# A change to a kernel

A Trainium2 kernel in Tile for eight cores. Each change is traced through the code before it is run; then its result is given, and at the end why.

## The inputs

From the reference program:

~~~python
D_MODEL = 1024
BATCH = 1
SEQ = 1024
DEPTH = 1
EPS = 1e-6
A_WIDTH = 768
A_GROUPS = 4
A_GROUP_DIM = A_WIDTH // A_GROUPS
CHUNK = 128
B_PATTERNS = ((128, 1), (512, 4), (2048, 16))
B_GROUPS = len(B_PATTERNS)
B_HEADS_PER_GROUP = 4
B_HEADS = B_GROUPS * B_HEADS_PER_GROUP
B_HEAD_DIM = 64
B_QKV_WIDTH = B_HEADS * B_HEAD_DIM
B_OUT_WIDTH = B_HEADS_PER_GROUP * B_HEAD_DIM
BLOCK = 128
MEM_LEN = 256
M_HEADS = 4
M_HEAD_DIM = 128
M_WIDTH = M_HEADS * M_HEAD_DIM
N_BRANCHES = 3
REL_BUCKETS = 32
REL_MAX_DISTANCE = 2048
IN_SIZES = (A_WIDTH, A_WIDTH, A_WIDTH,
            B_QKV_WIDTH, B_QKV_WIDTH, B_QKV_WIDTH, B_OUT_WIDTH,
            M_WIDTH, M_WIDTH,
            N_BRANCHES * D_MODEL)
IN_TOTAL = sum(IN_SIZES)
kernel_name = "hybrid_sgu_dilated_memory_block"
_first_inputs = setup_float32
_narrow_inputs = setup_float32
~~~

The reference program's inputs, by name, type and shape, before any split over the cores:

~~~text
x: bfloat16 [1, 1024, 1024]
mem: bfloat16 [1, 256, 1024]
norm_w: bfloat16 [1024]
w_in: bfloat16 [1024, 8960]
gate_b: bfloat16 [3, 1024]
a_v_norm_w: bfloat16 [768]
a_v_norm_b: bfloat16 [768]
a_spatial_w: bfloat16 [4, 128, 128]
a_spatial_b: bfloat16 [4, 128]
b_q_norm_w: bfloat16 [64]
b_k_norm_w: bfloat16 [64]
rel_bias: bfloat16 [32, 12]
mem_norm_w: bfloat16 [1024]
m_w_kv: bfloat16 [1024, 1024]
m_q_norm_w: bfloat16 [128]
m_k_norm_w: bfloat16 [128]
proj_a: bfloat16 [768, 1024]
proj_b: bfloat16 [256, 1024]
proj_m: bfloat16 [512, 1024]
w_out: bfloat16 [1024, 1024]
~~~

## The kernel

This version passes the check below.

~~~python
import math
import ml_dtypes
import numpy as np
import concourse.bass as bass
from concourse import mybir
from concourse.libnrt import (
    TRN2_NUM_CORES_PER_NODE,
    PhysicalAddress,
    get_dma_mask_from_physical,
    logical_to_physical_core_id,
)
from concourse.kernels.custom_comms.operand import DstId, remote_transfer
BF = mybir.dt.bfloat16
F32 = mybir.dt.float32
ACT = mybir.ActivationFunctionType
ALU = mybir.AluOpType
AX = mybir.AxisListType
GROUPS = [list(range(8))]
EPS = 1e-6
NEG = -1e30
LW = 384
def input_shard_spec():
    t = ("core_a", "core_b")
    return {
        "x": (None, t, None),
        "gate_b": (None, "hbm"),
        "a_v_norm_w": ("hbm",),
        "a_v_norm_b": ("hbm",),
        "a_spatial_w": ("hbm", None, None),
        "a_spatial_b": ("hbm", None),
        "m_w_kv": (None, ("core_a", "core_b", "hbm")),
        "proj_a": (None, "hbm"),
        "proj_b": (None, "hbm"),
        "proj_m": (None, "hbm"),
        "w_out": (None, "hbm"),
    }
def bucket_of(dist):
    d = np.asarray(dist)
    df = np.maximum(d, 1).astype(np.float32)
    large = 16 + (
        np.log(df / np.float32(16)).astype(np.float32) / np.float32(math.log(2048 / 16)) * np.float32(16)
    ).astype(np.int32)
    return np.where(d < 16, d, np.minimum(large, 31))
def bias_onehot():
    oh = np.zeros((33, 3, LW), np.float32)
    for i in range(LW):
        diff = 255 - i
        for kind in range(3):
            ok = diff >= 0 and (diff <= 128 if kind < 2 else diff % 4 == 0)
            if ok:
                oh[int(bucket_of(diff * (1 if kind == 0 else 4))), kind, i] = 1.0
            else:
                oh[32, kind, i] = NEG
    return oh.reshape(33, 3 * LW).astype(ml_dtypes.bfloat16)
def const_table():
    ident = np.eye(128, dtype=np.float32)
    bd = np.kron(np.eye(2), np.ones((64, 64))).astype(np.float32)
    perm = np.zeros((2, 2, 128, 128), np.float32)
    for n in range(2):
        for p in range(128):
            tok = 128 * n + p
            r, i = tok % 4, tok // 4
            perm[n, r // 2, p, (r % 2) * 64 + i] = 1.0
    e = np.zeros((128, 3, 128), np.float32)
    e[0, 0, :] = 1
    e[0, 1, :64] = 1
    e[32, 1, 64:] = 1
    e[32, 2, :] = 1
    causal = (np.arange(128)[:, None] <= np.arange(128)[None, :]).astype(np.float32)
    cols = [ident, bd, np.ones((128, 128), np.float32), causal]
    cols += [perm[n, t] for n in range(2) for t in range(2)]
    cols += [e.reshape(128, 384), ident[::-1]]
    return np.concatenate(cols, 1).astype(ml_dtypes.bfloat16)
def halo_mask():
    m = np.zeros((8, 128, 3), np.float32)
    m[0:4, :, 0] = math.sqrt(128.0)
    m[4:8, :, 1] = 1.0
    m[0:2, :, 2] = NEG
    return m
def assign(masks, n):
    taken, out = 0, [0] * len(masks)
    for i in sorted(range(len(masks)), key=lambda i: bin(masks[i]).count("1")):
        eng = [e for e in range(16) if (masks[i] & ~taken) >> e & 1][:n]
        assert len(eng) == n
        for e in eng:
            out[i] |= 1 << e
        taken |= out[i]
    return out
class Sender:
    def __init__(self, tc, cc):
        self.tc, self.cc = tc, cc
    def __call__(self, *sends):
        for arm in self.tc.SwitchCoreId([mybir.EngineType.Pool], n=4 * TRN2_NUM_CORES_PER_NODE):
            r = arm.logical % 8
            base = arm.logical - r
            for sem, plan, n_eng, *local in sends:
                if plan is None:
                    self.cc.wait_inc(sem, 32, acquire_for_writing=n_eng, block_collective=True)
                    continue
                todo = plan(r)
                if len(todo[0]) == 4:
                    sem = todo[0][3]
                    todo = [todo[0][:3]]
                phys = [logical_to_physical_core_id(base + d, arm.node_id_4, trn_type="TRN2") for d, _, _ in todo]
                engs = assign([get_dma_mask_from_physical(arm.pa.phys, p) for p in phys], n_eng)
                pas = [PhysicalAddress.from_phys(p) for p in phys]
                if len(todo) == 1:
                    self.cc.remote_dma(
                        todo[0][1], todo[0][2], remote_sem=sem, pid=pas[0].pnc, routing_id=pas[0].rid,
                        dma_engine_mask=engs[0], local_sem=local[0] if local else None,
                    )
                else:
                    self.cc.remote_dma_fused([
                        remote_transfer(
                            dst_ids=[DstId(rid=pa.rid, pnc=pa.pnc)], dma_engine_mask=m, remote_sem=sem.sem,
                            src=src, dst=dst,
                        )
                        for pa, m, (_, dst, src) in zip(pas, engs, todo)
                    ])
def kernel(tc, ins, outs):
    nc = tc.nc
    consts = nc.inline_tensor(const_table(), name="const_tab")
    oh_d = nc.inline_tensor(bias_onehot(), name="bias_oh")
    hm_d = nc.inline_tensor(halo_mask(), name="halo_tab")
    with (
        tc.sbuf_pool(name="sb", bufs=1) as sb,
        tc.sbuf_pool(name="wk", bufs=2) as wk,
        tc.psum_pool(name="pm", bufs=4) as pm,
        tc.psum_pool(name="pb", bufs=2) as pb,
        tc.tile_pool(name="dr", bufs=1, space=bass.MemoryType.DRAM) as dr,
    ):
        def T(shape, dt=BF, name=None, tag=None):
            return sb.tile(shape, dt, name=name, tag=tag or name)
        R = {
            "KV": T([128, 4, 256], name="rKV"),
            "ST": T([128, 4], F32, name="rST"),
            "A": T([128, 4, 6, 64], name="rA"),
            "H": T([128, 2, 128], name="rH"),
            "O": T([128, 2, 3, 160], name="rO"),
            "YA": T([128, 3, 256], name="rYA"),
            "YBM": T([128, 3, 256], name="rYBM"),
            "M": T([128, 2, 4, 128], name="rM"),
            "Out": T([128, 2, 2, 8, 256], name="rOut"),
        }
        with tc.collective(replica_groups=GROUPS, shared_outs=[t[:] for t in R.values()], sems=15) as cc:
            with tc.manual_schedule():
                body(tc, nc, ins, outs[0], consts, oh_d, hm_d, wk, pm, pb, dr, T, cc, R)
def body(tc, nc, ins, out, consts, oh_d, hm_d, wk, pm, pb, dr, T, cc, R):
    send = Sender(tc, cc)
    V, A, P, G, S = nc.vector, nc.scalar, nc.tensor, nc.gpsimd, nc.sync
    sems = iter(cc.sems)
    w_in = ins["w_in"]
    rKV, rST, rA, rH, rO, rYA, rYBM, rM, rOut = (
        R[k] for k in ("KV", "ST", "A", "H", "O", "YA", "YBM", "M", "Out"))
    def psum(shape, dt=F32):
        return pm.tile(shape, dt, name="mm")
    def mm(o, l, r, start, stop):
        P.matmul(o, lhsT=l, rhs=r, start=start, stop=stop)
    big = []
    def load(dst, src, depth=3):
        ld = S.dma_start(out=dst, in_=src)
        if len(big) >= depth:
            tc.add_manual_dep(
                ld.ins, big[-depth].ins.name,
                mybir.DependencyInfo(mybir.DependencyClass.Sync, mybir.DependencyReason.DATA), reason="in flight")
        big.append(ld)
    A.preload_act_table_set("natural_log_exp_and_others")
    warm = T([128, 256], name="warm")
    V.memset(warm[:], 0.0)
    x_sb = T([128, 2, 1024], name="x_sb", tag="tA")
    for n, eng in ((0, S), (1, A)):
        eng.dma_start(out=x_sb[:, n], in_=ins["x"][0, n * 128:(n + 1) * 128, :])
    ct = T([128, 1536], name="ct")
    A.dma_start(out=ct[:, 0:128], in_=consts[:, 0:128])
    prx = T([8, 128], name="prx")
    A.dma_start(out=prx[:], in_=ins["norm_w"].rearrange("(k p) -> k p", p=128))
    pid = nc.partition_id()
    c = pid & 1
    wq12 = T([128, 8, 3, 256], name="wq12", tag="tD")
    def load12(kind):
        load(wq12[:, :, kind, :],
             w_in[:, bass.ds(2560 + kind * 768 + c * 256, 256)].rearrange("(k p) n -> p k n", p=128))
    wq0 = T([128, 8, 3, 128], name="wq0", tag="tE")
    def load0(kind):
        load(wq0[:, :, kind, :],
             w_in[:, bass.ds(2304 + kind * 768 + c * 128, 128)].rearrange("(k p) n -> p k n", p=128))
    load12(0)
    load12(1)
    S.dma_start(out=ct[:, 128:384], in_=consts[:, 128:384])
    load12(2)
    prm = T([4, 128], name="prm")
    for i, nm in ((0, "b_q_norm_w"), (1, "b_k_norm_w")):
        src = ins[nm][:]
        S.dma_start(out=prm[i:i + 1, :],
                    in_=bass.AP(tensor=src.tensor, offset=src.offset, ap=[[0, 1], [0, 2], [1, 64]]))
    load0(0)
    S.dma_start(out=prm[2:3, :], in_=ins["m_q_norm_w"].rearrange("(k p) -> k p", p=128))
    S.dma_start(out=prm[3:4, :], in_=ins["m_k_norm_w"].rearrange("(k p) -> k p", p=128))
    load0(1)
    rb = T([33, 6], name="rb")
    V.memset(rb[32:33], 1.0)
    S.dma_start(out=rb[0:32, 0:2], in_=ins["rel_bias"][:, bass.ds(c * 2, 2)])
    S.dma_start(out=rb[0:32, 2:6], in_=ins["rel_bias"][:, bass.ds(4 + c * 4, 4)])
    load0(2)
    oh = T([33, 2, LW], name="oh")
    S.dma_start(out=oh[:, 0], in_=oh_d[:, 0:LW])
    S.dma_start(out=oh[:, 1], in_=oh_d[:, bass.ds((c + 1) * LW, LW)])
    def wload(name, col, n, pieces=1, hook=None):
        t = T([128, 8, n], name=name)
        kk = 8 // pieces
        for i in range(pieces):
            load(t[:, i * kk:(i + 1) * kk],
                 w_in[i * kk * 128:(i + 1) * kk * 128, bass.ds(col, n)].rearrange("(k p) n -> p k n", p=128))
            if hook and i == 0:
                hook()
        return t
    w_mq = wload("w_mq", 4864 + c * 256, 256)
    cs = T([128, 3], F32, name="cs")
    S.dma_start(out=cs[:], in_=hm_d[bass.ds(pid, 1)].rearrange("a p k -> p (a k)"))
    isk, hm = cs[:, 0:2], cs[:, 2:3]
    mem_sb = T([128, 2, 1024], name="mem_sb", tag="tB")
    load(mem_sb[:], ins["mem"][0].rearrange("(n p) d -> p n d", p=128))
    memw = T([128, 8], name="memw")
    S.dma_start(out=memw[:], in_=ins["mem_norm_w"].rearrange("(p j) -> p j", j=8))
    wkv = T([128, 8, 128], name="wkv")
    load(wkv[:], ins["m_w_kv"].rearrange("(p j) n -> p j n", j=8))
    ld = dr.tile([6, LW], BF, name="ld")
    bt = T([128, 6, 256], name="bt")
    lb0 = T([2, LW], name="lb0")
    lb1 = T([4, LW], name="lb1")
    mh = T([128, 2], F32, name="mh")
    V.memset(mh[:], -0.5)
    epb = T([128, 3], F32, name="epb")
    V.memset(epb[:, 0:1], 64 * EPS)
    V.memset(epb[:, 1:2], 128 * EPS)
    V.memset(epb[:, 2:3], EPS)
    ident = ct[:, 0:128]
    bdiag = ct[:, 128:256]
    ones = ct[:, 256:384]
    causal = ct[:, 384:512]
    perm = [[ct[:, 512 + (n * 2 + t) * 128:640 + (n * 2 + t) * 128] for t in range(2)] for n in range(2)]
    flip = ct[:, 1408:1536]
    erow = [ct[:, 1024 + f * 128:1152 + f * 128] for f in range(3)]
    qp0 = T([128, 2, 256], name="qp0")
    qp12 = T([128, 2, 2, 256], name="qp12")
    vv = T([128, 2, 512], name="vv")
    va = T([128, 7, 2, 66], name="va")
    def keep_warm(n):
        wps = pb.tile([128, 256], F32, name="sp")
        for i in range(n):
            mm(wps[:], warm[:, 0:128], warm[:], True, True)
    keep_warm(11)
    def squares(src, n, ss):
        junk = wk.tile([128, 1024], BF, name="junk")
        V.scalar_tensor_tensor(junk[:, 0:512], src[:, n, 0:512], 1.0 / 1024, src[:, n, 0:512], op0=ALU.mult,
                               op1=ALU.mult, accum_out=ss[:, n, 0:1])
        A.activation(junk[:, 512:1024], src[:, n, 512:1024], ACT.Square, scale=1.0 / 32, accum_out=ss[:, n, 1:2])
        V.tensor_scalar(ss[:, n, 0:1], ss[:, n, 0:1], EPS, None, op0=ALU.add)
    def row_rstd(n, ss):
        A.activation(ss[:, n, 0:1], ss[:, n, 1:2], ACT.Ln, bias=ss[:, n, 0:1])
        A.activation(ss[:, n, 0:1], ss[:, n, 0:1], ACT.Exp, scale=-0.5)
    def row_diag(n, ss, dg):
        V.tensor_scalar(dg[:, n], ident, ss[:, n, 0:1], None, op0=ALU.mult)
    hT = T([128, 8, 256], name="hT")
    xss = T([128, 2, 2], F32, name="xss")
    dgx = T([128, 2, 128], name="dgx")
    pt = T([128, 8], F32, name="pt")
    def x_T(n):
        for kk in range(2):
            tp = pm.tile([128, 4, 128], F32, name="mm")
            for k4 in range(4):
                k = kk * 4 + k4
                mm(tp[:, k4], x_sb[:, n, k * 128:(k + 1) * 128], dgx[:, n], True, True)
            cut = 4 if kk == 0 else 0 if n == 0 else 2
            for k4 in range(cut, 4):
                k = kk * 4 + k4
                A.activation(hT[:, k, n * 128:(n + 1) * 128], tp[:, k4], ACT.Copy, scale=pt[:, k:k + 1])
            if cut:
                V.tensor_tensor(
                    hT[:, kk * 4:kk * 4 + cut, n * 128:(n + 1) * 128], tp[:, 0:cut],
                    pt[:, kk * 4:kk * 4 + cut].unsqueeze(2).to_broadcast([128, cut, 128]), op=ALU.mult)
    pp = pb.tile([128, 8], BF, name="tp")
    P.transpose(pp[:], prx[:], ident[0:8, 0:8])
    squares(x_sb, 0, xss)
    row_rstd(0, xss)
    squares(x_sb, 1, xss)
    row_diag(0, xss, dgx)
    row_rstd(1, xss)
    V.tensor_copy(pt[:], pp[:])
    x_T(0)
    row_diag(1, xss, dgx)
    x_T(1)
    keep_warm(6)
    for t in (qp0, qp12, vv):
        G.memset(t[:], 0.0)
    G.memset(va[:], 1.0)
    pn = T([128, 4], F32, name="pn")
    wkm = T([128, 1], F32, name="wkm")
    def head_params():
        pp = pb.tile([128, 4], BF, name="tp")
        P.transpose(pp[:], prm[:], ident[0:4, 0:4])
        V.tensor_copy(pn[:], pp[:])
        V.tensor_scalar(pn[:, 1:2], pn[:, 1:2], 8.0, None, op0=ALU.mult)
    def projT_steps(ps, w, col):
        for k in range(8):
            mm(ps, w[:, k, col * 128:(col + 1) * 128], hT[:, k], k == 0, k == 7)
            if k == 3:
                yield
    def projT(ps, w, col):
        for _ in projT_steps(ps, w, col):
            pass
    def rnorm(src, mat, eb, width):
        sq = wk.tile([128, 512], BF, name="sq")
        A.activation(sq[:, 0:width], src, ACT.Square)
        def rest():
            ssp = pb.tile([128, width], F32, name="sp")
            mm(ssp[:], mat, sq[:, 0:width], True, True)
            rr = wk.tile([128, 512], F32, name="rr")
            A.activation(rr[:, 0:width], ssp[:], ACT.Ln, bias=epb[:, eb:eb + 1])
            A.activation(rr[:, 0:width], rr[:, 0:width], ACT.Exp, scale=-0.5)
            return rr[:, 0:width]
        return rest
    sA = T([128, 4, 6, 64], name="sA")
    def to_sA(kind, ps, wcol, rr):
        for hp in range(2):
            V.scalar_tensor_tensor(
                sA[:, :, kind * 2 + hp, :], ps[:, hp].rearrange("p (i r) -> p r i", r=4), wcol,
                rr[:, hp * 256:(hp + 1) * 256].rearrange("p (i r) -> p r i", r=4), op0=ALU.mult, op1=ALU.mult)
    pq = []
    rest = []
    for kind in range(3):
        ps = psum([128, 2, 256])
        for hp in range(2):
            for k in range(8):
                mm(ps[:, hp], wq12[:, k, kind, hp * 128:(hp + 1) * 128], hT[:, k], k == 0, k == 7)
        pq.append(ps)
        if kind == 1:
            head_params()
        if kind > 0:
            to_sA(kind - 1, pq[kind - 1], pn[:, 0:1] if kind == 1 else pn[:, 1:2], rest[kind - 1]())
        if kind < 2:
            rest.append(rnorm(ps[:].rearrange("p a b -> p (a b)"), bdiag, 0, 512))
    A.activation(sA[:, :, 4, :], pq[2][:, 0].rearrange("p (i r) -> p r i", r=4), ACT.Copy)
    V.tensor_copy(sA[:, :, 5, :], pq[2][:, 1].rearrange("p (i r) -> p r i", r=4))
    s = next(sems)
    send((s, lambda r: [(2 * t + r % 2, rA[:, r // 2], sA[:, t]) for t in range(4)], 4))
    cc.wait_inc(s, 16, acquire=[rA[:]])
    lp0 = pb.tile([2, LW], F32, name="tp")
    mm(lp0[:], rb[:, 0:2], oh[:, 0], True, True)
    V.tensor_copy(lb0[:], lp0[:])
    lp1 = pb.tile([4, LW], F32, name="tp")
    mm(lp1[:], rb[:, 2:6], oh[:, 1], True, True)
    A.activation(lb1[:], lp1[:], ACT.Copy)
    def lb_store():
        S.dma_start(out=ld[0:2], in_=lb0[:])
        S.dma_start(out=ld[2:6], in_=lb1[:])
    w_av = wload("w_av", 768 + c * 384, 384, 2)
    w_au = wload("w_au", 0 + c * 384, 384, 2, lb_store)
    S.dma_start(out=ct[:, 384:1536], in_=consts[:, 384:1536])
    base = ld[0, :]
    S.dma_start(out=bt[:], in_=bass.AP(tensor=base.tensor, offset=base.offset, ap=[[1, 128], [LW, 6], [1, 256]]))
    prg = T([12, 128], name="prg")
    S.dma_start(out=prg[:], in_=ins["gate_b"].rearrange("b (m p) -> (b m) p", p=128))
    sw = T([128, 2, 128], name="sw")
    S.dma_start(out=sw[:], in_=ins["a_spatial_w"].rearrange("g t s -> t g s"))
    bs = T([128, 128], name="bs")
    G.memset(bs[:], 0.0)
    S.dma_start(out=bs[0:1, :], in_=ins["a_spatial_b"][0:1, :])
    S.dma_start(out=bs[32:33, :], in_=ins["a_spatial_b"][1:2, :])
    lnw = T([128, 384], name="lnw")
    lnb = T([128, 384], name="lnb")
    S.dma_start(out=lnw[:], in_=ins["a_v_norm_w"][:].partition_broadcast(128))
    S.dma_start(out=lnb[:], in_=ins["a_v_norm_b"][:].partition_broadcast(128))
    w_az = wload("w_az", 1536 + c * 384, 384, 2)
    w_bz = wload("w_bz", 4608 + c * 128, 128)
    w_mz = wload("w_mz", 5376 + c * 256, 256)
    w_g = [wload("w_g%d" % b, 5888 + b * 1024 + c * 512, 512, 2) for b in range(3)]
    def pload(t, src, kt):
        rows = kt // 2 * 128
        for half in range(2):
            off = (c if half == 0 else 1 - c) * rows
            load(t[:, half], src[bass.ds(off, rows), :].rearrange("(k p) n -> p k n", p=128))
        return t
    late = T([128, 8, 512], name="late_w", tag="tD")
    late2 = T([128, 3, 2, 512], name="late2_w", tag="tE")
    pa_w = pload(T([128, 2, 3, 512], name="pa_w"), ins["proj_a"], 6)
    pm_w = pload(late2[:, 0:2].rearrange("p a k n -> p a k n"), ins["proj_m"], 4)
    pb_w = pload(late2[:, 2:3].rearrange("p a (b k) n -> p (a b) k n", k=1), ins["proj_b"], 2)
    wo_w = pload(late[:].rearrange("p (a k) n -> p a k n", a=2), ins["w_out"], 8)
    xres = T([128, 2, 512], name="xres", tag="tA")
    load(xres[:], ins["x"][0, :, bass.ds(c * 512, 512)].rearrange("(n p) d -> p n d", p=128))
    mss = T([128, 2, 2], F32, name="mss")
    dgm = T([128, 2, 128], name="dgm")
    for n in range(2):
        squares(mem_sb, n, mss)
    k0 = T([128, 2, 2, 128], name="k0")
    ps = psum([128, 2, 256])
    for kind in range(2):
        for k in range(8):
            mm(ps[:, kind], wq0[:, k, kind, :], hT[:, k], k == 0, k == 7)
    rest0 = rnorm(ps[:].rearrange("p a b -> p (a b)"), bdiag, 0, 512)
    pv = psum([128, 256])
    for k in range(8):
        mm(pv[:], wq0[:, k, 2, :], hT[:, k], k == 0, k == 7)
    for n in range(2):
        row_rstd(n, mss)
        row_diag(n, mss, dgm)
    V.tensor_scalar(wkm[:], pn[:, 3:4], isk[:, 0:1], None, op0=ALU.mult)
    G.tensor_tensor(wkv[:], wkv[:], memw[:].unsqueeze(2).to_broadcast([128, 8, 128]), op=ALU.mult)
    psm = psum([128, 512])
    for h in range(2):
        projT(psm[:, h * 256:(h + 1) * 256], w_mq, h)
    restm = rnorm(psm[:], ones, 1, 512)
    memT = T([128, 8, 256], name="memT")
    def mem_T(n):
        mv_ = mem_sb[:, n].rearrange("p (q j) -> p j q", j=8)
        for kk in range(2):
            tp = pb.tile([128, 4, 128], F32, name="tp")
            for k4 in range(4):
                mm(tp[:, k4], mv_[:, kk * 4 + k4], dgm[:, n], True, True)
            dst = memT[:, kk * 4:kk * 4 + 4, n * 128:(n + 1) * 128]
            if kk:
                A.activation(dst, tp[:], ACT.Copy)
            else:
                V.tensor_copy(dst, tp[:])
    mem_T(0)
    mqT = T([128, 2, 256], name="mqT")
    V.scalar_tensor_tensor(mqT[:].rearrange("p a b -> p (a b)"), psm[:], pn[:, 2:3], restm(), op0=ALU.mult, op1=ALU.mult)
    mem_T(1)
    rr = rest0().rearrange("p (a b) -> p a b", a=2)
    A.activation(k0[:, :, 1, :], pv[:].rearrange("p (n t) -> p n t", n=2), ACT.Copy)
    V.scalar_tensor_tensor(
        k0[:, :, 0, :], ps[:, 1].rearrange("p (n t) -> p n t", n=2), pn[:, 1:2],
        rr[:, 1].rearrange("p (n t) -> p n t", n=2), op0=ALU.mult, op1=ALU.mult)
    for h in range(2):
        sl = slice(h * 64, h * 64 + 64)
        V.scalar_tensor_tensor(qp0[sl, h], ps[sl, 0], pn[sl, 0:1], rr[sl, 0], op0=ALU.mult, op1=ALU.mult)
    s = next(sems)
    send((s, lambda r: [((r + 2) % 8, rH[:], k0[:, 1])], 8))
    cc.wait_inc(s, 8, acquire=[rH[:]])
    gv = T([128, 2, 384], F32, name="gv")
    st = T([128, 4], F32, name="st")
    def proj_av(n):
        ps = psum([128, 384])
        for k in range(8):
            mm(ps[:], hT[:, k, n * 128:(n + 1) * 128], w_av[:, k], k == 0, k == 7)
        return ps
    for g in range(2):
        for h in range(2):
            sl = slice(h * 64, h * 64 + 64)
            V.tensor_copy(qp12[sl, g, h].rearrange("p (t i) -> p t i", t=4), rA[sl, :, g, :])
    vp = T([128, 2, 256], name="vp")
    for g in range(2):
        V.tensor_copy(vp[:, g].rearrange("p (t i) -> p t i", t=4), rA[:, :, 4 + g, :])
    bh = T([128, 2, 256], name="bh")
    def v_tiles(srcs, slot0):
        n = len(srcs)
        tp = pb.tile([128, n, 128], BF, name="tp")
        for i, s in enumerate(srcs):
            P.transpose(tp[:, i], s, ident)
        V.tensor_copy(va[:, slot0:slot0 + n, :, 0:64], tp[:].rearrange("p n (h d) -> p n h d", h=2))
    swT = T([128, 2, 128], name="swT")
    mv = T([128, 2, 2, 128], name="mv")
    gb = T([128, 12], F32, name="gb")
    def prep_b():
        v_tiles([vp[:, g, n * 128:(n + 1) * 128] for g in range(2) for n in range(2)], 3)
    def prep_0():
        V.tensor_scalar(bh[:, :, 0:128], bt[:, 0:2, 0:128], hm, None, op0=ALU.add)
        V.tensor_copy(bh[:, :, 128:256], bt[:, 0:2, 128:256])
        v_tiles([rH[:, 1], k0[:, 0, 1], k0[:, 1, 1]], 0)
    def prep_a():
        tp = pb.tile([128, 2, 128], BF, name="tp")
        for g in range(2):
            P.transpose(tp[:, g], sw[:, g], ident)
        V.tensor_tensor(swT[:], tp[:], causal.unsqueeze(1).to_broadcast([128, 2, 128]), op=ALU.mult)
        tp = pb.tile([128, 12], BF, name="tp")
        P.transpose(tp[:], prg[:], ident[0:12, 0:12])
        V.tensor_scalar(gb[:], tp[:], 0.5, None, op0=ALU.mult)
    def prep_m():
        tp = pb.tile([128, 2, 2, 128], BF, name="tp")
        for kt in range(2):
            for h in range(2):
                P.transpose(tp[:, kt, h], rKV[:, 2 + h, kt * 128:(kt + 1) * 128], ident)
        V.tensor_copy(mv[:], tp[:])
    pav = [proj_av(0)]
    kvp = psum([128, 256])
    for k in range(8):
        mm(kvp[:], wkv[:, k], memT[:, k], k == 0, k == 7)
    restk = rnorm(kvp[:], ones, 1, 256)
    pav.append(proj_av(1))
    sKV = T([128, 256], name="sKV")
    rr = restk()
    V.tensor_scalar(rr, rr, wkm[:], isk[:, 1:2], op0=ALU.mult, op1=ALU.add)
    V.tensor_tensor(sKV[:], kvp[:], rr, op=ALU.mult)
    s = next(sems)
    send((s, lambda r: [(2 * t + (r % 4) // 2, rKV[:, (r // 4) * 2 + r % 2], sKV[:]) for t in range(4)], 4))
    cc.wait_inc(s, 16, acquire=[rKV[:]])
    for n in range(2):
        A.activation(gv[:, n], pav[n][:], ACT.Gelu, accum_out=st[:, n:n + 1])
    uT = T([128, 3, 256], name="uT")
    ps = psum([128, 2, 256])
    projT(ps[:, 0], w_au, 0)
    prep_b()
    projT(ps[:, 1], w_au, 1)
    A.activation(uT[:, 0:2], ps[:], ACT.Gelu)
    prep_a()
    for n in range(2):
        junk = wk.tile([128, 1024], BF, name="junk")
        V.scalar_tensor_tensor(junk[:, 0:384], gv[:, n], 1.0, gv[:, n], op0=ALU.mult, op1=ALU.mult, accum_out=st[:, 2 + n:3 + n])
    s = next(sems)
    send((s, lambda r: [(r ^ 1, rST[:], st[:])], 16))
    cc.wait_inc(s, 16, acquire=[rST[:]])
    ps = psum([128, 256])
    projT(ps[:], w_au, 2)
    A.activation(uT[:, 2], ps[:], ACT.Gelu)
    A.preload_act_table_set("exp_and_others")
    def layer_norm():
        mom = T([128, 4], F32, name="mom")
        V.tensor_tensor(mom[:], st[:], rST[:], op=ALU.add)
        V.tensor_scalar(mom[:], mom[:], 1.0 / 768, None, op0=ALU.mult)
        var = T([128, 2], F32, name="var")
        V.scalar_tensor_tensor(var[:], mom[:, 0:2], -1.0, mom[:, 0:2], op0=ALU.mult, op1=ALU.mult)
        V.tensor_tensor(var[:], var[:], mom[:, 2:4], op=ALU.add)
        V.tensor_scalar(var[:], var[:], 0.0, EPS, op0=ALU.max, op1=ALU.add)
        G.tensor_tensor(var[:], var[:], mh[:], op=ALU.pow)
        yield
        for n in range(2):
            vn = wk.tile([128, 384], F32, name="vn")
            V.tensor_scalar(vn[:], gv[:, n], mom[:, n:n + 1], var[:, n:n + 1], op0=ALU.subtract, op1=ALU.mult)
            G.tensor_tensor(vn[:], vn[:], lnw[:], op=ALU.mult)
            for g in range(2):
                G.tensor_tensor(
                    vv[:, n, g * 320:g * 320 + 192], vn[:, g * 192:(g + 1) * 192], lnb[:, g * 192:(g + 1) * 192],
                    op=ALU.add)
            yield
    def unit(qs, ks, bias, vslots, dst):
        nk = len(ks)
        w = 128 * nk
        sp = pb.tile([128, 2, w], F32, name="sp")
        for h in range(2):
            for i, kx in enumerate(ks):
                mm(sp[:, h, i * 128:(i + 1) * 128], qs[h], kx, i == 0, False)
            mm(sp[:, h], flip, bias[h], False, True)
        V.reduce_max(dst[:, :, 65], sp[:], axis=AX.X, negate=True)
        nm = wk.tile([128, 2], F32, name="nm")
        V.tensor_copy(nm[:], dst[:, :, 65])
        pe = wk.tile([128, 2, w], BF, name="pe")
        for h in range(2):
            A.activation(pe[:, h], sp[:, h], ACT.Exp, bias=nm[:, h:h + 1])
        yield
        yield
        tp = pb.tile([128, 2, nk, 128], BF, name="tp")
        for h in range(2):
            for i in range(nk):
                P.transpose(tp[:, h, i], pe[:, h, i * 128:(i + 1) * 128], ident)
        pT = wk.tile([128, 2, nk, 128], BF, name="pT")
        V.tensor_copy(pT[:], tp[:])
        yield
        op = pb.tile([128, 2, 65], F32, name="sp")
        for h in range(2):
            for i in range(nk):
                mm(op[:, h], pT[:, h, i], va[:, vslots[i], h, 0:65], i == 0, i == nk - 1)
        V.tensor_copy(dst[:, :, 0:65], op[:])
        yield
    oS = T([128, 2, 2, 2, 66], name="oS")
    o0 = T([128, 2, 2, 66], name="o0")
    pTm = T([128, 2, 2, 2, 128], name="pTm")
    def unit12(g, n):
        return unit([qp12[:, g, h, n * 128:(n + 1) * 128] for h in range(2)],
                    [rA[:, 2 * i:2 * i + 2, 2 + g, :] for i in range(n + 1)],
                    [bt[:, 2 + 2 * g + h, 0 if n else 128:256] for h in range(2)],
                    [3 + g * 2 + i for i in range(n + 1)], oS[:, n, g])
    def unit0(n):
        return unit([qp0[:, h, n * 128:(n + 1) * 128] for h in range(2)],
                    [rH[:, 0] if n == 0 else k0[:, 0, 0], k0[:, n, 0]],
                    [(bh if n == 0 else bt)[:, h] for h in range(2)], [n, n + 1], o0[:, n])
    def unitM(n):
        sp = pb.tile([128, 2, 256], F32, name="sp")
        for h in range(2):
            mm(sp[:, h], mqT[:, h, n * 128:(n + 1) * 128], rKV[:, h], True, True)
        nm = wk.tile([128, 2], F32, name="nm")
        V.reduce_max(nm[:], sp[:], axis=AX.X, negate=True)
        pe = wk.tile([128, 2, 256], BF, name="pe")
        ll = wk.tile([128, 2], F32, name="ll")
        for h in range(2):
            A.activation(pe[:, h], sp[:, h], ACT.Exp, bias=nm[:, h:h + 1], accum_out=ll[:, h:h + 1])
        yield
        V.reciprocal(ll[:], ll[:])
        for h in range(2):
            V.tensor_scalar(pe[:, h], pe[:, h], ll[:, h:h + 1], None, op0=ALU.mult)
        yield
        tp = pb.tile([128, 2, 2, 128], BF, name="tp")
        for h in range(2):
            for i in range(2):
                P.transpose(tp[:, h, i], pe[:, h, i * 128:(i + 1) * 128], ident)
        V.tensor_copy(pTm[:, :, :, n, :], tp[:])
        yield
        yield
    Z = {}
    pending = []
    thg = T([128, 3, 4, 256], name="thg")
    uz = T([128, 3, 256], name="uz")
    yA = T([128, 3, 256], name="yA")
    yBM = T([128, 3, 256], name="yBM")
    yB, yM, rYB, rYM = yBM[:, 0:1], yBM[:, 1:3], rYBM[:, 0:1], rYBM[:, 1:3]
    def zpair(name, jobs):
        ps = psum([128, 2, 256])
        for j, (w, col) in enumerate(jobs):
            yield from projT_steps(ps[:, j], w, col)
            if j == 0:
                yield
        th = wk.tile([128, 2, 256], BF, name="th")
        A.activation(th[:], ps[:], ACT.Tanh, scale=0.5)
        Z[name] = T([128, 2, 256], name=name)
        def finish():
            V.scalar_tensor_tensor(Z[name][:], th[:], 1.0, ps[:], op0=ALU.add, op1=ALU.mult)
            if name == "z01":
                G.tensor_tensor(uz[:, 0:2], uT[:, 0:2], Z[name][:], op=ALU.mult)
            if name == "z2b":
                G.tensor_tensor(uz[:, 2], uT[:, 2], Z[name][:, 0], op=ALU.mult)
        pending.append(finish)
        yield
    def gate(b, n):
        ps = psum([128, 4, 128])
        for m in range(4):
            for k in range(8):
                mm(ps[:, m], w_g[b][:, k, m * 128:(m + 1) * 128], hT[:, k, n * 128:(n + 1) * 128], k == 0, k == 7)
            if m < 3:
                yield
        for m in range(4):
            A.activation(thg[:, b, m, n * 128:(n + 1) * 128], ps[:, m], ACT.Tanh, scale=0.5,
                         bias=gb[:, b * 4 + m:b * 4 + m + 1])
        yield
    mg = [T([128, 4, 128], name="mg%d" % n) for n in range(2)]
    mT = T([128, 2, 4, 128], name="mT")
    def gated(n, b, own, peer, w, kt, dst, m0=0, m1=4):
        ps = psum([128, m1 - m0, 128])
        for m in range(m0, m1):
            for half, y in ((0, own), (1, peer)):
                for k in range(kt):
                    mm(ps[:, m - m0], w[:, half, k, m * 128:(m + 1) * 128], y[:, k, n * 128:(n + 1) * 128],
                       half == 0 and k == 0, half == 1 and k == kt - 1)
            if m in (0, 2):
                yield
        V.scalar_tensor_tensor(dst[:, m0:m1], thg[:, b, m0:m1, n * 128:(n + 1) * 128], 1.0,
                               ps[:], op0=ALU.add, op1=ALU.mult)
        yield
    blocks = [[(0, 0)], [(1, 0), (2, 1)], [(3, 1)]]
    def y_a():
        for f in range(3):
            ps = psum([128, 2, 128])
            for n in range(2):
                for j, (b, g) in enumerate(blocks[f]):
                    mm(ps[:, n], vv[:, n, b * 128:(b + 1) * 128], swT[:, g], j == 0, False)
                mm(ps[:, n], erow[f], bs[:], False, True)
            V.scalar_tensor_tensor(
                yA[:, f], ps[:].rearrange("p n t -> p (n t)"), 0.5, uz[:, f], op0=ALU.mult, op1=ALU.mult)
        s = next(sems)
        send((s, lambda r: [(r ^ 1, rYA[:], yA[:])], 16))
        cc.wait_inc(s, 16, acquire=[rYA[:]])
        yield
    def y_m():
        ps = psum([128, 2, 256])
        for h in range(2):
            for i in range(2):
                mm(ps[:, h], mv[:, i, h], pTm[:, h, i].rearrange("p n t -> p (n t)"), i == 0, i == 1)
        V.scalar_tensor_tensor(yM, ps[:], 0.5, Z["zm"][:], op0=ALU.mult, op1=ALU.mult)
        s = next(sems)
        send((s, lambda r: [(r ^ 1, rYBM[:], yBM[:])], 16))
        cc.wait_inc(s, 16, acquire=[rYBM[:]])
    def fill():
        yield from zpair("z01", [(w_az, 0), (w_az, 1)])
        yield from zpair("z2b", [(w_az, 2), (w_bz, 0)])
        yield from zpair("zm", [(w_mz, 0), (w_mz, 1)])
        yield from gate(0, 0)
        yield from gate(1, 0)
        yield from y_a()
        yield from gate(2, 0)
        yield from gated(0, 0, yA, rYA, pa_w, 3, mg[0])
        yield from gate(0, 1)
        yield from gate(1, 1)
        yield from gate(2, 1)
        yield from gated(1, 0, yA, rYA, pa_w, 3, mg[1])
    def combine():
        o4 = rO[:, :, :, 0:132].rearrange("p t g (h d) -> p t g h d", h=2)
        nmv = T([128, 2, 2], F32, name="nmv")
        V.tensor_reduce(nmv[:], o4[:, :, :, :, 65].rearrange("p t g h -> p t h g"), axis=AX.X, op=ALU.min)
        eg = T([128, 2, 3, 2], F32, name="eg")
        V.tensor_tensor(eg[:], nmv[:].unsqueeze(2).to_broadcast([128, 2, 3, 2]), o4[:, :, :, :, 65], op=ALU.subtract)
        A.activation(eg[:], eg[:], ACT.Exp)
        yield
        lt = T([128, 2, 3, 2], F32, name="lt")
        V.tensor_tensor(lt[:], eg[:], o4[:, :, :, :, 64], op=ALU.mult)
        V.tensor_reduce(nmv[:], lt[:].rearrange("p t g h -> p t h g"), axis=AX.X, op=ALU.add)
        V.reciprocal(nmv[:], nmv[:])
        V.tensor_tensor(eg[:], eg[:], nmv[:].unsqueeze(2).to_broadcast([128, 2, 3, 2]), op=ALU.mult)
        yc = T([128, 2, 3, 2, 64], name="yc")
        V.tensor_tensor(
            yc[:].rearrange("p t g h d -> p (t g) h d"), o4.rearrange("p t g h d -> p (t g) h d")[:, :, :, 0:64],
            eg[:].rearrange("p t g h -> p (t g) h").unsqueeze(3).to_broadcast([128, 6, 2, 64]), op=ALU.mult)
        for g in (1, 2):
            V.tensor_tensor(yc[:, :, 0], yc[:, :, 0], yc[:, :, g], op=ALU.add)
        yield
        tp = pb.tile([128, 2, 128], BF, name="tp")
        for t in range(2):
            P.transpose(tp[:, t], yc[:, t, 0].rearrange("p h d -> p (h d)"), ident)
        V.scalar_tensor_tensor(
            yB[:, 0].rearrange("p (i r) -> p r i", r=4), tp[:].rearrange("p t (r i) -> p (t r) i", r=2), 0.5,
            Z["z2b"][:, 1].rearrange("p (i r) -> p r i", r=4), op0=ALU.mult, op1=ALU.mult)
        yield
    comb = combine()
    filler = fill()
    F = lambda: next(filler, None)
    units = [unit12(0, 0), unit12(0, 1), unit12(1, 0), unit12(1, 1), unit0(0), unit0(1), unitM(0), unitM(1)]
    ln = layer_norm()
    for j in range(len(units) + 2):
        if j >= 2:
            next(units[j - 2])
        while pending:
            pending.pop(0)()
        if j == 5:
            s = next(sems)
            oSf = oS[:].rearrange("p n g h d -> p n g (h d)")
            send((s, lambda r: [
                (2 * t + hp, rO[(r // 2 % 2) * 64:(r // 2 % 2) * 64 + 64, r // 4, 1 + r % 2, 0:132],
                 oSf[(t % 2) * 64:(t % 2) * 64 + 64, t // 2, hp]) for t in range(4) for hp in range(2)], 2))
            cc.wait_inc(s, 16, acquire=[rO[:, :, 1:3]])
        if j < len(units):
            next(units[j])
        F()
        F()
        if 1 <= j <= len(units):
            next(units[j - 1])
        if j < len(units):
            next(units[j])
        if j in (3, 4, 5):
            next(ln, None)
        if j == 2:
            prep_0()
        if j == 3:
            prep_m()
        if j == 7:
            op = pb.tile([128, 2, 132], F32, name="sp")
            for t in range(2):
                for n in range(2):
                    mm(op[:, t], perm[n][t], o0[:, n].rearrange("p h d -> p (h d)"), n == 0, n == 1)
            V.tensor_copy(rO[:, :, 0, 0:132], op[:])
            next(comb)
        if j == 8:
            next(comb)
        F()
    def merge_b(n):
        tb = wk.tile([128, 4, 128], BF, name="tb")
        for _ in gated(n, 1, yB, rYB, pb_w, 1, tb):
            pass
        V.tensor_tensor(mg[n][:], mg[n][:], tb[:], op=ALU.add)
    def merge_m(n):
        tm = wk.tile([128, 4, 128], BF, name="tm")
        for m0 in (0, 2):
            for _ in gated(n, 2, yM, rYM, pm_w, 2, tm, m0, m0 + 2):
                pass
            V.tensor_tensor(mT[:, n, m0:m0 + 2], tm[:, m0:m0 + 2], mg[n][:, m0:m0 + 2], op=ALU.add)
        s = next(sems)
        return s, (s, lambda r: [(r ^ 1, rM[:, n], mT[:, n])], 16)
    F()
    F()
    next(comb)
    y_m()
    for _ in range(4):
        F()
    merge_b(0)
    s, out0 = merge_m(0)
    send(out0)
    cc.wait_inc(s, 16, acquire=[rM[:, 0]])
    for _ in filler:
        pass
    merge_b(1)
    oo = [[T([128, 256], name="oo%d%d" % (n, q)) for q in range(2)] for n in range(2)]
    s7 = {}
    own = next(sems)
    done = next(sems)
    pso = {}
    def wo(n, half, q):
        y = (mT, rM)[half]
        if half == 0:
            pso[n, q] = psum([128, 256])
        ps = pso[n, q]
        for k in range(4):
            mm(ps[:], y[:, n, k], wo_w[:, half, k, q * 256:(q + 1) * 256],
               half == 0 and k == 0, half == 1 and k == 3)
        if half == 1:
            V.scalar_tensor_tensor(oo[n][q][:], ps[:], 0.5, xres[:, n, q * 256:(q + 1) * 256],
                                   op0=ALU.mult, op1=ALU.add)
    def out_send(n, q):
        s7[n, q] = next(sems)
        return (s7[n, q], lambda r: [
            (0, rOut[:, n, q, r], oo[n][q][:]) if r else (0, rOut[:, n, q, 0, 0:8], oo[n][q][:, 0:8], own)], 8, done)
    wo(0, 0, 0)
    wo(0, 1, 0)
    sm1, merged1 = merge_m(1)
    wo(0, 0, 1)
    wo(0, 1, 1)
    send(out_send(0, 0), merged1, out_send(0, 1))
    cc.wait_inc(sm1, 16, acquire=[rM[:, 1]])
    wo(1, 0, 0)
    wo(1, 0, 1)
    wo(1, 1, 0)
    wo(1, 1, 1)
    send(out_send(1, 0), out_send(1, 1), (done, None, [oo[n][q][:] for n in range(2) for q in range(2)]))
    dst = out[0].rearrange("(t n p) (c q d) -> n c q p t d", n=2, p=128, c=2, q=2)
    with tc.If(pid == 0):
        for n in range(2):
            for q in range(2):
                A.dma_start(out=dst[n, 0, q, :, 0], in_=oo[n][q][:])
        for n in range(2):
            for q in range(2):
                cc.wait_inc(s7[n, q], 56, acquire=[rOut[:, n, q, 1:8]])
                ro = rOut[:, n, q].rearrange("p (t c) d -> p c t d", c=2)
                S.dma_start(out=dst[n, 1, q], in_=ro[:, 1])
                S.dma_start(out=dst[n, 0, q, :, 1:4], in_=ro[:, 0, 1:4])
        cc.wait_inc(own, 32, acquire=[rOut[:, :, :, 0]])
~~~

## The check

Each version is built for the chip and then run in the instruction-level simulator with its race detector on. The run must end, and the outputs must be finite and agree with the reference within bounds. A version can fail by a data race, a semaphore race, a deadlock, NaN or inf, wrong values, a read of memory that it has not written, or a refusal by the build. The simulator fills memory that was never written with NaN and refuses most reads of bytes that still belong to an earlier tile. Tile gives a tile its slot at its first write; tiles of one tag take their slots in the order in which the code first writes them, while other ready work may be reordered; a deadlock over slots is found when the kernel is built.

## Change 1, to the kernel above

~~~diff
--- before.py
+++ after.py
@@ -244,12 +244,15 @@
     qp0 = T([128, 2, 256], name="qp0")
     qp12 = T([128, 2, 2, 256], name="qp12")
     vv = T([128, 2, 512], name="vv")
+    for t in (qp0, qp12, vv):
+        G.memset(t[:], 0.0)
     va = T([128, 7, 2, 66], name="va")
+    G.memset(va[:], 1.0)
     def keep_warm(n):
         wps = pb.tile([128, 256], F32, name="sp")
         for i in range(n):
             mm(wps[:], warm[:, 0:128], warm[:], True, True)
-    keep_warm(11)
+    keep_warm(14)
     def squares(src, n, ss):
         junk = wk.tile([128, 1024], BF, name="junk")
         V.scalar_tensor_tensor(junk[:, 0:512], src[:, n, 0:512], 1.0 / 1024, src[:, n, 0:512], op0=ALU.mult,
@@ -265,20 +268,23 @@
     xss = T([128, 2, 2], F32, name="xss")
     dgx = T([128, 2, 128], name="dgx")
     pt = T([128, 8], F32, name="pt")
-    def x_T(n):
-        for kk in range(2):
-            tp = pm.tile([128, 4, 128], F32, name="mm")
-            for k4 in range(4):
-                k = kk * 4 + k4
-                mm(tp[:, k4], x_sb[:, n, k * 128:(k + 1) * 128], dgx[:, n], True, True)
-            cut = 4 if kk == 0 else 0 if n == 0 else 2
-            for k4 in range(cut, 4):
-                k = kk * 4 + k4
-                A.activation(hT[:, k, n * 128:(n + 1) * 128], tp[:, k4], ACT.Copy, scale=pt[:, k:k + 1])
-            if cut:
-                V.tensor_tensor(
-                    hT[:, kk * 4:kk * 4 + cut, n * 128:(n + 1) * 128], tp[:, 0:cut],
-                    pt[:, kk * 4:kk * 4 + cut].unsqueeze(2).to_broadcast([128, cut, 128]), op=ALU.mult)
+    def x_T(n, pieces):
+        todo = []
+        for k0, k1, on_act, pool, nm in pieces:
+            tp = pool.tile([128, k1 - k0, 128], F32, name=nm)
+            for k in range(k0, k1):
+                mm(tp[:, k - k0], x_sb[:, n, k * 128:(k + 1) * 128], dgx[:, n], True, True)
+            todo.append((k0, k1, on_act, tp))
+        def evac():
+            cols = slice(n * 128, (n + 1) * 128)
+            for k0, k1, on_act, tp in todo:
+                if on_act:
+                    for k in range(k0, k1):
+                        A.activation(hT[:, k, cols], tp[:, k - k0], ACT.Copy, scale=pt[:, k:k + 1])
+                else:
+                    V.tensor_tensor(hT[:, k0:k1, cols], tp[:],
+                                    pt[:, k0:k1].unsqueeze(2).to_broadcast([128, k1 - k0, 128]), op=ALU.mult)
+        return evac
     pp = pb.tile([128, 8], BF, name="tp")
     P.transpose(pp[:], prx[:], ident[0:8, 0:8])
     squares(x_sb, 0, xss)
@@ -287,13 +293,13 @@
     row_diag(0, xss, dgx)
     row_rstd(1, xss)
     V.tensor_copy(pt[:], pp[:])
-    x_T(0)
+    evac0 = x_T(0, [(0, 4, False, pm, "mm"), (4, 8, True, pm, "mm")])
+    keep_warm(4)
     row_diag(1, xss, dgx)
-    x_T(1)
-    keep_warm(6)
-    for t in (qp0, qp12, vv):
-        G.memset(t[:], 0.0)
-    G.memset(va[:], 1.0)
+    evac0()
+    evac1 = x_T(1, [(0, 4, False, pm, "mm"), (4, 6, True, pm, "mm"), (6, 8, False, pb, "sp")])
+    evac1()
+    keep_warm(4)
     pn = T([128, 4], F32, name="pn")
     wkm = T([128, 1], F32, name="wkm")
     def head_params():
~~~

### Trace

1. Hunks, in order.
   - Hunk 1 moves four `G.memset` calls (on `qp0`, `qp12`, `vv`, `va`) ahead of the first `keep_warm`, and raises that call from 11 to 14 matmuls (tag "sp" of `pb`).
   - Hunk 2 rewrites `x_T`: it takes a list of pieces, allocates one PSUM tile per piece from a given pool and tag, issues the matmuls, and returns a closure `evac` that copies PSUM to `hT`.
   - Hunk 3 calls `x_T(0, ...)`, `keep_warm(4)`, `row_diag(1, ...)`, `evac0()`, `x_T(1, ...)`, `evac1()`, `keep_warm(4)`. It drops `keep_warm(6)` and the old memset place. No semaphore of `cc`, no send and no DMA is touched.

2. Moved memsets. Does any tile get its fill before it exists, or does something write it in between? `qp0`, `qp12` and `vv` are made on the three lines above the loop, and `va` on the line above its own memset. Each has a tag of its own with bufs=1, so first writing it earlier waits for no release. The first other writers come far later: `V.scalar_tensor_tensor(qp0[sl, h], ...)`, `V.tensor_copy(qp12[sl, g, h]...)`, `V.tensor_copy(va[:, slot0:slot0 + n, :, 0:64], ...)`, and `G.tensor_tensor(vv[:, n, ...])`. All still follow the memsets in code, so the tracked write-after-write edges have the same direction as before. Loop variable `t` is rebound at body level. Later code such as `for t in range(2)` inside `perm` is a comprehension, and the sends' `t` lives in their own lambdas' comprehensions, so nothing reads the leftover value.

3. GpSimd neighbours. In code the four memsets into SBUF now come ahead of the `x_T` calls; before, they came after them. The next printed GpSimd instructions are the Pool arms of `send` and `G.memset(bs[:], 0.0)`, which touch other bytes. The memsets write SBUF only, so the ban on GpSimd in PSUM is not met. They may hold the port pair that VectorE shares, which the Trainium skill (SBUF page) describes as one side blocking until the other ends: a matter of time, not of values.

4. Python scoping in `x_T`. Could `k0` in `for k0, k1, on_act, pool, nm in pieces` clobber the body's later tile `k0 = T([128, 2, 2, 128], name="k0")`? It is assigned inside `x_T`, hence local there; `evac` has its own `for k0, k1, on_act, tp in todo`, local again. `nm` and `tp` are local likewise. `evac` captures `n` and `todo` from its own call of `x_T`, so `evac0` keeps n = 0 after `x_T(1, ...)` runs. Late binding does no harm.

5. Coverage of `hT`. For n = 0 the pieces are (0,4) on VectorE and (4,8) on ScalarE: k = 0..3 and 4..7, columns 0..127. For n = 1 they are (0,4) VectorE, (4,6) ScalarE, (6,8) VectorE: k = 0..7, columns 128..255. First trip: `mm(tp[:, 0], x_sb[:, 0, 0:128], dgx[:, 0], True, True)`. Middle, n = 1, k = 4: `tp[:, 0]` from columns 512..639, read back as `tp[:, k - k0]` = `tp[:, 0]` with `pt[:, 4:5]`. Last, n = 1, k = 7: `tp[:, 1]` from columns 896..1023, evacuated as `hT[:, 6:8, 128:256]` times `pt[:, 6:8]` broadcast to [128, 2, 128]. Shapes agree: `tp[:]` is [128, 2, 128]. Each of the sixteen blocks is written exactly once before `hT` is read by the projections.

6. PSUM flags. Every matmul of `x_T` is a one-shot group with start and stop, each on 128 columns of its own. A later start in the same bank clears bits and leaves the data (PSUM page of the Trainium skill), and nothing adds onto the earlier blocks. So a bank holding four, or two, finished blocks reads back intact.

7. Operands. `V.tensor_tensor` takes one PSUM tensor (`tp`) and one SBUF tensor (`pt`), within the rule of at most one PSUM tensor input. `A.activation(... ACT.Copy, scale=pt[:, k:k + 1])` is a per-partition fp32 scale of [128, 1]. Outputs are bf16 in SBUF, so the 4-byte rule for PSUM writes does not come up.

8. Banks and slots. `pm` has 4 slots of "mm"; `pb` has 2 each of "sp" and "tp", one bank each. Largest new tile is 4*128*4 = 2048 bytes, a bank; the "sp" piece is 1024 bytes. No tag is added, so the total stays 8 banks.
   "mm" order: x_T(0) takes two, x_T(1) takes two, four in all, so none waits. The fifth, `ps = psum([128, 2, 256])` for kind 0, needs a release by `evac0`, which is issued earlier.
   "sp" order: 14 warm matmuls, 4 warm matmuls, piece (6,8), 4 warm matmuls, then `ssp` in `rnorm`. The third tile reuses a slot whose only accessors are TensorE matmuls that come earlier on the same queue. The fourth likewise needs only the warm tile's release or the piece's, and `evac1()` stands before the last `keep_warm(4)` in code.

9. Does any cross-engine ring arise? Follow the queues.
   - TensorE: warm, transpose `pp`, x_T(0) needing `dgx[:, 0]`, warm 4, x_T(1) needing `dgx[:, 1]`, warm 4, projections.
   - VectorE: squares 0, squares 1, `row_diag(0)`, copy of `pt`, `row_diag(1)`, evac0 half, evac1 two pieces.
   - ScalarE: Ln/Exp of row 0 and row 1 around the Square, evac0's four copies, evac1's two.

   `row_diag(1)` waits for `row_rstd(1)` on ScalarE, which waits only for VectorE's squares on row 1. evac0 waits for x_T(0); x_T(1) waits for `row_diag(1)`, ahead of evac0 on VectorE. All edges point backward in code order, so no ring closes.

10. Bank sharing between engines. Formerly one tile of n = 1 was read by both ScalarE and VectorE; now each piece is one tile with one reader. While VectorE reads the "sp" piece, `keep_warm(4)` writes the other "sp" slot or waits on the tracked release. Live tiles never share a bank, so no collision is left to order.

11. `pt` and `dgx` readers. `V.tensor_copy(pt[:], pp[:])` still precedes both evacuations; ScalarE's use is a tracked cross-engine edge. `dgx[:, 1]` is written after x_T(0) has read only `dgx[:, 0]`. `pt` and each half of `dgx` are whole before their first read.

12. Weighing. No fault was found. The riskiest new access is the "sp" tile for k = 6, 7 of n = 1, between two warm-up tiles of the same tag; `evac1()`, ahead of the last `keep_warm(4)` and of `ssp`, closes it. Deferring `evac0` past `row_diag(1)` removes a wait and adds none. The forecast is a pass.

Verdict before the run: it passes the check (chance of passing: 96 in 100).

### Result

The version passed the check.

## Why change 1 passed

A near version read memory that it had not written, or went out of bounds:

~~~text
concourse.bass_interp.WorkerFailure: Worker process crashed during simulation: 3 (exit code 1), 5 (exit code 1)
Worker 3 raised RuntimeError: Attempt to read data for sbuf tensor qp12_181 (id: 35) accessed memory that's partially uninitialized
(The other workers' errors are in this exception's `raised`, and on stderr.)
~~~

From that version to this one:

~~~diff
--- before.py
+++ after.py
@@ -245,5 +245,8 @@
     qp12 = T([128, 2, 2, 256], name="qp12")
     vv = T([128, 2, 512], name="vv")
+    for t in (qp0, qp12, vv):
+        G.memset(t[:], 0.0)
     va = T([128, 7, 2, 66], name="va")
+    G.memset(va[:], 1.0)
     def keep_warm(n):
         wps = pb.tile([128, 256], F32, name="sp")
~~~

The fills are the weak place. The third hunk deletes `G.memset(t[:], 0.0)` and `G.memset(va[:], 1.0)` from their old site, so the first hunk's copies are the only ones left.

The code makes them necessary. `V.tensor_copy(qp12[sl, g, h]...` writes 64 of the 128 partitions for each head `h`, while `unit12` passes `qp12[:, g, h, n * 128:(n + 1) * 128]`, all 128, to a matmul. The other 64 have only the memset as writer.

The near version lacks exactly these three added lines, which make four memset calls, and its message names `qp12` as "partially uninitialized". The check's rule that unwritten memory may not be read decides this; the message names no instruction, but the only reads of `qp12` in the code are the score matmuls of `unit`, fed by `unit12`.

By the code, the other fills matter too (not run): `qp0` has the same half-written form, `vv` columns 192 to 319 are written by no `G.tensor_tensor`, and `va` column 64 is read in `va[:, vslots[i], h, 0:65]` form but only 0:64 is copied. The memsets come before all these partial writes in code, so the tracked order keeps fill first.

The rewritten `x_T` still writes all 16 blocks of `hT`.

On a chip. No chip run of this version is shown, and a pass in the simulator leaves that open.

The trace in hindsight. The forecast was right. Step 2 kept fill before partial writes, but it never says why the fills are needed: half of each `qp12` head has no other writer. Step 12 therefore names the "sp" tile as riskiest, a lesser place.

Step 9, "waits only for VectorE's squares on row 1", is false: the Ln also reads `ss[:, n, 1:2]`, written by ScalarE's own Square. Step 12, "removes a wait and adds none", is false: VectorE's half of `evac0()` now queues behind `row_diag(1, ...)`, which needs `row_rstd(1, xss)`. No ring follows from either. Step 2, "Later code such as `for t in range(2)` inside `perm`", is false as well: `perm` is built above the new loop, and the later `for t in range(2)` under `if j == 7` is a plain loop at body level, which rebinds `t` before it is read, so no harm follows. The pass settles the slot order of step 8 and the scoping of step 4.

To carry over. When a change moves a fill, check that one copy survives before every partial write, and compare the partitions and columns later written with those the matmuls read.
